# A change to a kernel

A Trainium2 kernel in raw Bass. Each change is traced through the code before it is run; then its result is given, and at the end why.

## The inputs

From the reference program:

~~~python
D_MODEL = 1024
BATCH = 1
SEQ = 512
DEPTH = 2
CHUNK = 64
Q_BLOCK = 128
N_MIXERS = 2
SB_HEADS = 16
SB_HEAD_DIM = D_MODEL // SB_HEADS
DIFF_HEADS = 8
DIFF_HEAD_DIM = D_MODEL // (2 * DIFF_HEADS)
DIFF_V_DIM = 2 * DIFF_HEAD_DIM
ROPE_THETA = 500000.0
ROT_DIM = DIFF_HEAD_DIM // 4
D_FF = -(-8 * D_MODEL // (3 * 256)) * 256
EPS = 1e-6
NEG_INF = -1e30
N_SB = (DEPTH + 1) // 2
N_DIFF = DEPTH // 2
DEPTH_2 = 1
NORM_EPS = 1e-6
POOL_WINDOWS = (2, 4, 8, 16)
POOL_GROUPS = 4
POOL_WIDTH = D_MODEL // 2
POOL_GROUP_DIM = POOL_WIDTH // POOL_GROUPS
ATTN_HEADS = 8
ATTN_HEAD_DIM = 64
ATTN_WIDTH = ATTN_HEADS * ATTN_HEAD_DIM
SSD_HEAD_DIM = 64
SSD_WIDTH = D_MODEL
SSD_HEADS = SSD_WIDTH // SSD_HEAD_DIM
SSD_GROUPS = 2
SSD_STATE = 128
SSD_CONV = 4
SSD_CHUNK = 128
SSD_CONV_CH = SSD_WIDTH + 2 * SSD_GROUPS * SSD_STATE
N_BRANCH = 3
FFN_DIM = 2816
FFN_CONV = 3
IN_TOTAL = sum(IN_SPLITS)
_drawn_inputs = setup_inputs
def setup_inputs(seed=0):
    out = dict(first_inputs(seed))
    for name, value in second_inputs(seed + 1).items():
        if name != "x":
            out[name + "_2"] = value
    return out
def setup_inputs(seed=0):
    import zlib
    import numpy as np
    out = dict(_drawn_inputs(seed))
    spreads = {}
    factors = {'q_norm': 4.804,
     'k_norm': 4.826,
     'lambda_k1': 175.104,
     'lambda_q2': 6.997,
     'lambda_k2': 8.0,
     'sub_norm': 4.884,
     'norm_mix_2': 4.574,
     'ssd_conv_b_2': 6.147,
     'ssd_norm_2': 23.5,
     'norm_ffn_2': 6.045,
     'ffn_conv_b_2': 6.19,
     'norm_final_2': 25.535,
     'lambda_q1': 64.0,
     'ssd_d_2': 64.0,
     'pool_scale_2': 2.715}
    for name, (base, spread) in spreads.items():
        noise = np.random.default_rng([zlib.crc32(name.encode()), seed]).standard_normal(out[name].shape)
        drawn = base * np.exp(spread * noise) if base else spread * noise
        out[name] = jnp.asarray(drawn.astype(out[name].dtype))
    for name, factor in factors.items():
        out[name] = (out[name] * factor).astype(out[name].dtype)
    return out
~~~

## The kernel

This version passes the check below. Parts that the changes do not touch are left out, as marked.

~~~python
import numpy as np
import concourse.bass as bass
from concourse import mybir
from contextlib import ExitStack
P = 128
SEQ = 512
DM = 1024
KT = DM // P
DFF = 2816
FT = DFF // P
NB = SEQ // P
HIDE = -float(2 ** 100)
EPS = 1e-6
LAM_INIT = 0.8 - 0.6 * float(np.exp(-0.3 * 1))
PI = 3.1415925
TWO_PI = (6.28125, 0.0019350051879882812, 3.0198673e-07)
# ... lines 17 to 23 stand in the diff
T_HALF_PI = T_EPS + 1
T_EXACT = T_HALF_PI + 1
T_COLS = T_EXACT + len(EXACT) * P
POOL_WINDOWS = (2, 4, 8, 16)
X_Q, X_F, X_Z, X_XS = 512, 2048, 2056, 3080
X_BC = X_XS + DM
X_DT, X_GATE = 4616, 4632
BC_TILES = (0, 2, 1, 3)
def shape_tables():
    k, q = np.arange(P)[:, None], np.arange(P)[None, :]
# ... lines 34 to 40 stand in the diff
        "hide_causal": HIDE * (q > k),
        "hide_ssd": HIDE * (k > q),
        "pick": k % 64 == q,
        "ones64": k // 64 == q // 64,
        "rope_swap": -1.0 * ((q % 64 < 8) & (k == q + 8)) + 1.0 * ((q % 64 >= 8) & (q % 64 < 16) & (k == q - 8)),
    }
    out = np.zeros((P, T_COLS), np.float32)
    for n, name in enumerate(TABLES):
        out[:, n * P:(n + 1) * P] = t[name]
    for n, name in enumerate(EXACT):
        out[:, T_EXACT + n * P:T_EXACT + (n + 1) * P] = t[name]
    for g, w in enumerate(POOL_WINDOWS):
        out[:, T_RC + 16 * g:T_RC + 16 * g + 16] = 1.0 / np.minimum(np.arange(16) + 1, w)
    inv = (np.float32(500000.0) ** (-np.arange(0, 16, 2, dtype=np.float32) / np.float32(16))).astype(np.float32)
    lane = np.arange(P) % 64
    out[:, T_FREQ] = np.where(lane < 16, inv[lane % 8], 0.0)
# ... lines 57 to 63 left out
class At:
    def __init__(self, first, reg=None, step=0):
        self.first, self.reg, self.step = first, reg, step
    def __add__(self, k):
        return At(self.first + k, self.reg, self.step)
    def of(self, times, plus=0):
        k = times * self.first + plus
        return k if self.reg is None else self.reg * (times * self.step) + k
    @property
    def slot(self):
        return self.first % 2
    def half(self):
        return At(self.first // 2, self.reg, self.step // 2)
    def ds(self, size=1):
        return bass.ds(self.of(size), size)
    def ds_from(self, first):
        return bass.ds(self.of(1, first), 1)
    def scale(self, m):
        return At(self.first * m, self.reg, self.step * m)
class Steps:
    def __init__(self, eng, sem, start):
        self.eng, self.sem, self.start, self.n = eng, sem, start, 0
    def did(self, ins):
        ins.then_inc(self.sem, 1)
        self.n += 1
    def settle(self):
        self.eng.wait_ge(self.sem, self.start.of(1, self.n))
# ... lines 91 to 100 left out
def three_blocks(nc, tables, x, positions, attn_norm, w_in, w_out, q_norm, k_norm, lambda_q1, lambda_k1,
# ... lines 102 to 108 left out
    U_POOL, U_FD, U_FOX, U_BC, U_SSD, U_MRG = 200, 204, 205, 217, 221, 237
# ... lines 110 to 112 left out
    V_POOL, V_FD, V_FOX, V_BC, V_SSD, V_MRG = 168, 172, 173, 185, 189, 205
    R_INIT, R_WO, R_DN = 0, [8, 24, 40], [16, 32, 48]
    G_AFTER_WO, G_AFTER_DN = [R_FNORM, R_FNORM + 8, R_FNORM2], [R_ANORM + 8, R_MNORM, R_FINAL]
    ctx = ExitStack()
    with ctx:
        def sem(name):
            return ctx.enter_context(nc.semaphore(name))
# ... lines 120 to 138 left out
        cols = fixed("cols", [P, 16])
# ... lines 140 to 143 left out
        def place(at):
            at = [arena0 + at]
            def new(name, shape, dt=f32):
                t = nc.alloc_sbuf_tensor_at(name, shape, dt, offset=at[0])
                at[0] += 4 * int(np.prod(shape[1:])) + 31 & ~31
                assert at[0] <= nc.sbuf_usable_end, (name, at[0], nc.sbuf_usable_end)
                return t
            return new
        new = place(0)
# ... lines 153 to 155 left out
        exact_in = new("exact_in", [P, len(EXACT) * P])
        lam_in, lam_prod, lam_sum = new("lam_in", [P, 4, 64]), new("lam_prod", [P, 2, 64]), new("lam_sum", [P, 2])
        new = place(0)
        o_hi = new("o_hi", [P, KT, SEQ], f32r)
        o_lo = new("o_lo", [P, KT, SEQ], f32r)
        qb = [new(f"qb{s}", [P, SEQ]) for s in range(2)]
        kb = [new(f"kb{s}", [P, SEQ]) for s in range(2)]
        vf = new("vf", [P, SEQ])
        vt = [new(f"vt{s}", [P, NB, P]) for s in range(2)]
# ... lines 165 to 175 stand in the diff
        diff = [new(f"diff{s}", [P, SEQ]) for s in range(2)]
        diffT = new("diffT", [P, NB, SEQ])
        dmax, dsum, dinv = (new(f"d{k}", [P, 2, 2]) for k in ("max", "sum", "inv"))
        o_raw, o_sq, o_rs, o_n = (new(f"o_{k}", [P, SEQ]) for k in ("raw", "sq", "rs", "n"))
        new = place(0)
# ... lines 181 to 183 left out
        new = place(48 * 1024)
        y_raw = new("y_raw", [P, KT, SEQ])
        new = place(64 * 1024)
        pad = [new(f"pad{s}", [P, 16 + SEQ]) for s in range(3)]
        pdev, pout = new("pdev", [P, SEQ]), new("pout", [P, SEQ])
        new = place(64 * 1024)
# ... lines 190 to 196 left out
        new = place(64 * 1024)
# ... lines 198 to 208 left out
        new = place(32 * 1024)
# ... lines 210 to 213 left out
        new = place(91 * 1024)
        fd_z, fd_l = new("fd_z", [48, SEQ]), new("fd_l", [48, SEQ])
        fd_0, fd_c = new("fd_0", [48, SEQ]), new("fd_c", [48, SEQ])
        new = place(99 * 1024)
        fprob += [new(f"fprob{s}", [P, SEQ]) for s in (2, 3)]
        new = place(103 * 1024)
        grs = [new(f"grs{g}", [P, SEQ]) for g in range(2)]
        new = place(107 * 1024)
        c_plus, c_minus = new("c_plus", [P, SEQ], f32r), new("c_minus", [P, SEQ], f32r)
        dtT = new("dtT", [P, 2, NB, 16])
        new = place(64 * 1024)
# ... lines 225 to 227 left out
        new = place(107 * 1024)
        g_sig.append(new("g_sig1", [P, SEQ]))
        m_sum = new("m_sum", [P, SEQ])
        new = place(64 * 1024)
        fin = new("fin", [P, KT, SEQ])
        out_tok = new("out_tok", [P, NB, DM])
        new = place(96 * 1024)
        cpad = [new(f"cpad{s}", [P, 2 + SEQ]) for s in range(2)]
        cout = [new(f"cout{s}", [P, SEQ]) for s in range(2)]
        new = place(0)
        gu_hi = new("gu_hi", [P, FT, SEQ], f32r)
        gu_lo = new("gu_lo", [P, FT, SEQ], f32r)
        gate = new("gate", [P, SEQ])
        gate_s = new("gate_s", [P, SEQ])
# ... lines 242 to 248 stand in the diff
            n = TABLES.index(name)
            return tab[:, n * P:(n + 1) * P]
        def table_r(name):
            n = EXACT.index(name)
            return exact[:, n * P:(n + 1) * P]
# ... lines 254 to 261 left out
        evac = sem("evac")
        vec_tr, vec_ready = sem("vec_tr"), sem("vec_ready")
# ... lines 264 to 271 left out
        sb_z, sb_soft_t, sb_soft, sb_exp_in = sem("sb_z"), sem("sb_soft_t"), sem("sb_soft"), sem("sb_exp_in")
        sb_w, sb_pv, sb_vtr, sb_vt, sb_o = sem("sb_w"), sem("sb_pv"), sem("sb_vtr"), sem("sb_vt"), sem("sb_o")
        df_z, df_max, df_p, df_mix = sem("df_z"), sem("df_max"), sem("df_p"), sem("df_mix")
        df_tr, df_copied, df_pv, df_vtr, df_vt = sem("df_tr"), sem("df_copied"), sem("df_pv"), sem("df_vtr"), sem("df_vt")
        df_sq, df_sum, df_rs, df_rot, df_qk = sem("df_sq"), sem("df_sum"), sem("df_rs"), sem("df_rot"), sem("df_qk")
        df_osq, df_osum, df_ors, df_o = sem("df_osq"), sem("df_osum"), sem("df_ors"), sem("df_o")
# ... lines 278 to 295 left out
        def _(sp):
# ... lines 297 to 300 left out
            def load(u, w, col, kt0=0, kts=KT):
                sp.wait_ge(lo_ready, u.of(1, 1))
                if kts == 4:
                    sp.sem_inc(sp_turn, 1)
                sp.dma_start(raw[u.slot][:, 0:kts, :], kview(w)[:, kt0:kt0 + kts, bass.ds(col, P)])\
                  .then_inc(raw_in[u.slot], 16)
# ... lines 307 to 368 left out
            if until == 3:
# ... lines 370 to 374 left out
                for c, x0, n, s_in in ((0, X_F, 8, fd_in), (32, X_DT, 16, raw_in[u.slot])):
                    sp.dma_start(raw[u.slot][:, :, c:c + n], kview(w2)[:, :, x0:x0 + n]).then_inc(s_in, 16)
# ... lines 377 to 396 left out
            sp.wait_ge(resid, 3 * (R_DN[until - 1] + 8))
            sp.dma_start(out.rearrange("o (k p) t -> p (o k) t", p=P), xT[:, :, :]).then_inc(stored, 16)
            sp.wait_ge(stored, 16)
# ... lines 400 to 407 stand in the diff
                act.activation(w_hi[u.slot][:, :, :], raw[u.slot][:, :, :], ACT.Copy).then_inc(hi_ready, 1)
            def squares(v, r):
                act.wait_ge(evac, v.of(1, 1 + CREDIT))
                act.wait_ge(sq_sums, r.of(1, 2))
                act.activation(sq[:, :], xt[r.slot][:, :], ACT.Square).then_inc(sq_ready, 1)
            def token_scale(n, u=None):
# ... lines 414 to 417 left out
                act.activation(rsB[:, :], misc[:, :], ACT.Ln, scale=1.0 / DM, bias=eps_col).then_inc(rs_ready, 1)
                act.wait_ge(rs_ready, 2 * n + 1)
                act.activation(rsB[:, :], rsB[:, :], ACT.Exp, scale=-0.5).then_inc(rs_ready, 1)
            def rotary_and_exps():
                act.wait_ge(prep, PREP_TURN)
                act.activation(sinT[:, :], turn[:, :], ACT.Sin).then_inc(prep_act, 1)
                act.activation(whole[:, :], turn[:, :], ACT.Abs).then_inc(prep_act, 1)
                act.wait_ge(prep_act, 2)
                act.activation(cosT[:, :], whole[:, :], ACT.Sin, scale=-1.0, bias=tab[:, T_HALF_PI:T_HALF_PI + 1])\
                   .then_inc(prep_act, 1)
                act.preload_act_table_set("natural_log_exp_and_others")
                act.wait_ge(prep, PREP_LAM)
# ... lines 430 to 466 stand in the diff
                    N = P * (i + 1)
                    act.wait_ge(df_max, n.of(12, 3 * i + 3))
                    for m in range(2):
                        act.activation(prob[i % 2][m][:, 0:N], S[2 * (i % 2) + m][:, 0:N], ACT.Exp,
                                       bias=dmax[:, i % 2, m:m + 1], accum_out=dsum[:, i % 2, m:m + 1]).then_inc(df_p, 1)
                def qk_square(n, j):
                    act.wait_ge(evac, n.of(3, v0 + j + 1 + CREDIT))
                    act.activation(q_sq[:, :], q_raw[:, :], ACT.Square).then_inc(df_sq, 1)
                def qk_scale(n, j):
                    act.wait_ge(df_sum, n.of(2, j + 1))
                    act.activation(q_rs[:, :], (ob, S[0])[j][:, :], ACT.Ln, scale=1.0 / 64, bias=eps_col).then_inc(df_rs, 1)
                    act.wait_ge(df_rs, n.of(4, 2 * j + 1))
                    act.activation(q_rs[:, :], q_rs[:, :], ACT.Exp, scale=-0.5).then_inc(df_rs, 1)
                def out_norm(n):
# ... lines 481 to 483 left out
                    act.activation(o_rs[:, :], ob[:, :], ACT.Ln, scale=1.0 / P, bias=eps_col).then_inc(df_ors, 1)
                    act.wait_ge(df_ors, n.of(2, 2))
                    act.activation(o_rs[:, :], o_rs[:, :], ACT.Exp, scale=-0.5).then_inc(df_ors, 1)
                def head(n, last):
                    u = n.scale(3) + (u0 + 3)
                    hi(u + 1 if not last else At(u0 + 3 * KT + 1))
                    exps(n, 0)
                    exps(n, 1)
                    if not last:
                        qk_square(n + 1, 0)
                        hi(u + 2)
                    exps(n, 2)
                    exps(n, 3)
                    if not last:
                        qk_scale(n + 1, 0)
                        qk_square(n + 1, 1)
                        hi(u + 3)
                        qk_scale(n + 1, 1)
                    out_norm(n)
# ... lines 503 to 518 left out
            def swiglu(u0, v0):
                def one(f, last, first=False):
# ... lines 521 to 523 left out
                    act.wait_ge(evac, f.scale(2).of(1, v0 + 1 + CREDIT))
# ... lines 525 to 528 left out
            def forget_and_dt():
# ... lines 530 to 532 left out
                act.activation(fd_l[:, :], fd_z[:, :], ACT.Abs).then_inc(fd_soft, 1)
                act.wait_ge(fd_soft, 1)
                act.activation(fd_l[:, :], fd_l[:, :], ACT.Exp, scale=-1.0).then_inc(fd_soft, 1)
                act.wait_ge(fd_soft, 2)
                act.activation(fd_l[:, :], fd_l[:, :], ACT.Ln, bias=1.0).then_inc(fd_soft, 1)
                hi(At(U_FOX + 2))
                act.wait_ge(fd_step, FD_SUMS)
                for c in range(NB):
                    act.activation(fd_l[32:48, P * c:P * c + P], fd_c[32:48, P * c:P * c + P], ACT.Exp, scale=-1.0,
                                   bias=fd_c[32:48, P * c + P - 1:P * c + P]).then_inc(fd_dec, 1)
            def forgetting():
                def exps(H, i):
                    N = P * (i + 1)
                    act.wait_ge(fx_max, 8 * H + 2 * i + 2)
# ... lines 547 to 566 left out
            def ssd():
# ... lines 568 to 570 left out
                def silu_z(n):
                    act.wait_ge(evac, V_SSD + 2 * n + 2 + CREDIT)
                    act.activation(zs[n % 2][:, :], z_raw[:, :], ACT.Silu).then_inc(sd_z, 1)
                def group_scale(g):
                    act.wait_ge(sd_gs, 4 * g + 4)
                    act.activation(grs[g][:, :], S[3][:, :], ACT.Ln, scale=1.0 / 512, bias=eps_col).then_inc(sd_grs, 1)
                    act.wait_ge(sd_grs, 2 * g + 1)
                    act.activation(grs[g][:, :], grs[g][:, :], ACT.Exp, scale=-0.5).then_inc(sd_grs, 1)
# ... lines 579 to 601 left out
            def merge():
                def one(f, last, first=False):
                    for b in range(3):
# ... lines 605 to 607 left out
                        act.wait_ge(evac, f.of(6, V_MRG + 2 * b + 1 + CREDIT))
# ... lines 609 to 625 left out
            for f in range(KT):
# ... lines 627 to 630 left out
                if f == 0:
                    act.wait_ge(vec_ready, 1)
# ... lines 633 to 671 left out
        def _(dve):
            dve.sem_inc(evac, CREDIT)
            dve.sem_inc(lo_ready, CREDIT)
            dve.sem_inc(sq_sums, 1 + KT)
            for one_ahead in (sb_o, mg_step):
                dve.sem_inc(one_ahead, 1)
# ... lines 678 to 680 left out
            def split(u):
                dve.wait_ge(hi_ready, u.of(1, 1))
                dve.tensor_tensor(w_lo[u.slot][:, :, :], raw[u.slot][:, :, :], w_hi[u.slot][:, :, :].bitcast(f32),
                                  ALU.subtract).then_inc(lo_ready, 1)
            def residual_tile(v, u, f, r, gain, last):
# ... lines 686 to 690 left out
                dve.tensor_tensor(xt[r.slot][:, :], lin[v.slot][:, :], x_f, ALU.add).then_inc(evac, 1)
                dve.wait_ge(evac, v.of(1, LIN0))
# ... lines 693 to 697 left out
                if not last:
                    dve.wait_ge(sq_ready, r.of(1, 1 + CREDIT))
                    dve.wait_ge(sq_sums, r.of(1, 2))
                    dve.tensor_tensor(sq_sum[:, :], sq_sum[:, :], sq[:, :], ALU.add).then_inc(sq_sums, 1)
            def residual(v0, u0, r0, gain, per=1):
# ... lines 703 to 705 left out
                def one(f, last):
                    u = f.scale(per) + u0
                    end = last and u0 + per * (KT - 1) == UNITS - 1
                    if per == 3:
                        split(u)
                        if not end:
                            split(u + 1)
                    residual_tile(f + v0, u, f, f + r0, gain, last)
                    if not end:
                        split(u + 2)
                by_two(dve, KT, one)
            def stick_breaking(u0, v0):
                def qkv_tile(n, j):
                    v = n.scale(3) + (v0 + j)
                    leave(v, n.scale(3) + (u0 + j))
                    dst = (qb[n.slot], kb[n.slot], vf)[j]
                    dve.scalar_tensor_tensor(dst[:, :], lin[v.slot][:, :], 0.125 if j == 0 else 1.0, rsB[:, :],
                                             ALU.mult, ALU.mult).then_inc(evac, 1)
                def values(n):
# ... lines 725 to 762 stand in the diff
                dve.wait_ge(rs_ready, 2)
# ... lines 764 to 774 stand in the diff
                    s = Steps(dve, df_max, n.scale(12) + 3 * i)
                    dve.wait_ge(df_z, n.of(4, i + 1))
                    for m in range(2):
                        s.did(dve.tensor_reduce(dmax[:, i % 2, m:m + 1], S[2 * (i % 2) + m][:, 0:P * (i + 1)], AX.X, ALU.max))
                    s.settle()
                    s.did(dve.tensor_scalar(dmax[:, i % 2, :], dmax[:, i % 2, :], -1.0, None, ALU.mult))
                def mix(n, i):
                    N, c = P * (i + 1), i % 2
                    s = Steps(dve, df_mix, n.scale(16) + 4 * i)
# ... lines 784 to 786 left out
                    s.did(dve.tensor_scalar(dinv[:, c, 1:2], dinv[:, c, 1:2], cols[:, C_NLAM:C_NLAM + 1], None, ALU.mult))
                    s.settle()
                    s.did(dve.tensor_scalar(prob[c][1][:, 0:N], prob[c][1][:, 0:N], dinv[:, c, 1:2], None, ALU.mult))
# ... lines 790 to 792 left out
                def keep_turned(n, i):
                    if i == 0:
                        dve.wait_ge(df_pv, n.of(1, 1))
# ... lines 796 to 798 left out
                def qkv_tile(n, j):
# ... lines 800 to 804 left out
                    dve.tensor_tensor(dst[:, :], lin[v.slot][:, :], rsB[:, :], ALU.mult).then_inc(evac, 1)
# ... lines 806 to 821 left out
                def values(n):
                    dve.wait_ge(df_vtr, n.of(1, 1))
                    dve.tensor_copy(vt[n.slot][:, :, :], misc[:, :].rearrange("p (b c) -> p b c", b=NB)).then_inc(df_vt, 1)
                def take_output(n):
                    s = Steps(dve, df_o, n.scale(4))
                    dve.wait_ge(df_pv, n.of(1, 2))
                    s.did(dve.tensor_copy(o_raw[:, :], ob[:, :]))
                def output(n):
                    s = Steps(dve, df_o, n.scale(4) + 1)
                    dve.wait_ge(df_ors, n.of(2, 3))
                    s.did(dve.scalar_tensor_tensor(o_n[:, :], o_raw[:, :], cols[:, C_SUB:C_SUB + 1], o_rs[:, :], ALU.mult, ALU.mult))
                    s.settle()
                    s.did(dve.tensor_scalar(o_hi[:, n.ds(), :], o_n[:, :], 1.0, None, ALU.mult))
                    s.settle()
                    s.did(dve.tensor_tensor(o_lo[:, n.ds(), :], o_n[:, :], o_hi[:, n.ds(), :].bitcast(f32), ALU.subtract))
                def head(n, last):
                    u = n.scale(3) + (u0 + 3)
                    maxima(n, 0)
                    maxima(n, 1)
                    split(u + 1)
                    mix(n, 0)
                    mix(n, 1)
                    if not last:
                        qkv_tile(n + 1, 0)
                    keep_turned(n, 0)
                    maxima(n, 2)
                    keep_turned(n, 1)
                    maxima(n, 3)
                    if not last:
                        split(u + 2)
                    mix(n, 2)
                    mix(n, 3)
                    if not last:
                        qk_gain(n + 1, 0)
                        qkv_tile(n + 1, 1)
                        qk_turn(n + 1, 0)
                    keep_turned(n, 2)
                    keep_turned(n, 3)
                    if not last:
                        qk_gain(n + 1, 1)
                        qk_turn(n + 1, 1)
                        split(u + 3)
                    take_output(n)
                    if not last:
                        qkv_tile(n + 1, 2)
                        values(n + 1)
                    output(n)
# ... lines 869 to 879 left out
            def swiglu(layer, u0, v0):
                def one(f, last):
# ... lines 882 to 884 left out
                    dve.tensor_tensor(gate[:, :], lin[v.slot][:, :], rsB[:, :], ALU.mult).then_inc(evac, 1)
                    split(u + 2)
                    leave(v + 1, u + 1)
                    dve.tensor_tensor(up[:, :], lin[(v + 1).slot][:, :], rsB[:, :], ALU.mult).then_inc(evac, 1)
                    dve.wait_ge(evac, (v + 1).of(1, LIN0))
# ... lines 890 to 974 left out
            def forgetting():
# ... lines 976 to 983 left out
                def normal(H, i):
                    N = P * (i + 1)
# ... lines 986 to 999 left out
                for n in range(4):
                    u = U_FOX + 3 * (n + 1)
                    for a in range(2):
                        H = 2 * n + a
# ... lines 1004 to 1128 left out
            def merge():
                def one(f, last, post=(), first=False):
                    s = Steps(dve, mg_step, f.scale(4) + 1)
                    v0, u0 = f.scale(6) + V_MRG, f.scale(6) + U_MRG
# ... lines 1133 to 1159 left out
            def conv_swiglu(u0, v0):
# ... lines 1161 to 1163 left out
                def one(f, last):
                    for j in range(2):
# ... lines 1166 to 1168 left out
                        dve.tensor_tensor(cpad[j][:, 2:], lin[v.slot][:, :], rsB[:, :], ALU.mult).then_inc(evac, 1)
                        dve.wait_ge(evac, v.of(1, LIN0))
# ... lines 1171 to 1213 left out
            def finish_preparing():
                dve.wait_ge(vec_tr, 4)
                dve.tensor_copy(vec[:, 16:R_ALL], ob[:, 16:R_ALL]).then_inc(vec_ready, 1)
                dve.wait_ge(vec_ready, 2)
# ... lines 1218 to 1230 left out
            def h_lo_tile(f):
                if f == 0:
                    dve.wait_ge(vec_ready, 1)
                dve.wait_ge(x_hi, f + 1)
                dve.wait_ge(x_kept, f + 1)
                dve.scalar_tensor_tensor(h_lo[:, f, :], xT[:, f, :], vec[:, R_ANORM + f:R_ANORM + f + 1],
                                         h_hi[:, f, :].bitcast(f32), ALU.mult, ALU.subtract).then_inc(resid, 3)
            for f in range(KT):
                dve.wait_ge(x_tr, f + 1)
                dve.tensor_copy(xT[:, f, :], S[f % 4][:, :]).then_inc(x_kept, 1)
                if f == 0:
                    dve.wait_ge(vec_tr, 1)
                    dve.tensor_copy(vec[:, 0:16], ob[:, 0:16]).then_inc(vec_ready, 1)
# ... lines 1244 to 1267 left out
                conv_swiglu(U_FF[2], V_FF[2])
                residual(V_DN[2], U_DN[2] + 2, R_DN[2], G_AFTER_DN[2], 3)
                final()
# ... lines 1271 to 1278 stand in the diff
                for part in parts:
                    if part == 0:
                        pe.wait_ge(hi_ready, u.of(1, 1))
                        if first:
                            pe.wait_ge(evac, v.of(1, 1))
                    if part == 2:
                        pe.wait_ge(lo_ready, u.of(1, 1 + CREDIT))
                    for k in ks:
                        if late and part < 2 and k == kts - 1:
                            pe.wait_ge(late[0], late[1 + part])
                        ins = pe.matmul(acc, (wh, wh, wl)[part][:, k, :], (hi, lo, hi)[part][:, k0 + k, :],
                                        start=first and part == 0 and k == 0, stop=last and part == 2 and k == kts - 1)
                if 2 in parts and ks[-1] == kts - 1:
                    ins.then_inc(lin_done, 1)
            def sum_squares(r0):
                pe.wait_ge(sq_sums, r0 + KT + 1)
                pe.matmul(misc[:, :], table("ones"), sq_sum[:, :], start=True, stop=False)
                pe.wait_ge(sq_ready, r0 + KT + CREDIT)
                pe.matmul(misc[:, :], table("ones"), sq[:, :], start=False, stop=True).then_inc(ss_done, 1)
# ... lines 1298 to 1333 stand in the diff
                    for b in range(NB):
                        ins = pe.transpose(misc[:, b * P:(b + 1) * P], vf[:, b * P:(b + 1) * P], table("ident"))
                    ins.then_inc(sb_vtr, 1)
# ... lines 1337 to 1369 stand in the diff
                def scores(n, i):
                    N = P * (i + 1)
                    if i >= 2:
                        pe.wait_ge(df_p, n.of(8, 2 * (i - 1)))
                    for m in range(2):
                        rows_, dst = slice(64 * m, 64 * m + 64), S[2 * (i % 2) + m]
                        pe.matmul(dst[:, 0:N], qb[n.slot][rows_, P * i:P * i + P], kb[n.slot][rows_, 0:N], start=True, stop=True)
                    for m in range(2):
                        ins = pe.matmul(S[2 * (i % 2) + m][:, P * i:N], table_r("ident"), table_r("hide_diff"), start=False,
                                        stop=True, skip_group_check=True)
                    ins.then_inc(df_z, 1)
# ... lines 1381 to 1387 left out
                def qk_sum(n, j, ahead=True):
# ... lines 1389 to 1391 left out
                    pe.matmul((ob, S[0])[j][:, :], table("ones64"), q_sq[:, :], start=True, stop=True).then_inc(df_sum, 1)
                def qk_swap(n, j):
                    pe.wait_ge(df_qk, n.of(8, 4 * j + 1))
                    pe.matmul((ob, S[0])[j][:, :], table("rope_swap"), q_n[:, :], start=True, stop=True).then_inc(df_rot, 1)
                def weigh(n, last):
                    pe.wait_ge(df_copied, n.of(4, 4))
                    if not last:
                        pe.wait_ge(df_qk, n.of(8, 12))
                    pe.wait_ge(df_vt, n.of(1, 1))
                    for j in range(NB):
                        ins = pe.matmul(ob[:, P * j:SEQ], vt[n.slot][:, j, :], diffT[:, j, P * j:SEQ], start=j == 0, stop=j == NB - 1)
                    ins.then_inc(df_pv, 1)
                def turn_values(n, v_at):
                    pe.wait_ge(evac, v_at)
# ... lines 1406 to 1408 left out
                def out_sum(n):
                    pe.wait_ge(df_osq, n.of(1, 1))
                    pe.matmul(ob[:, :], table("ones"), o_sq[:, :], start=True, stop=True).then_inc(df_osum, 1)
                def linear(n, j, parts=(0, 1, 2), late=None):
                    product(n.scale(3) + (u0 + j), n.scale(3) + (v0 + j), h_hi, h_lo, parts=parts, late=late)
                def head(n, last):
                    pe.wait_ge(df_qk, n.of(8, 8))
                    scores(n, 0)
                    scores(n, 1)
                    if not last:
                        linear(n + 1, 0)
                    else:
                        pe.wait_ge(df_o, n.of(4))
                        begin_out(1, 0, (0, 1, 2))
                    pe.wait_ge(df_vt, n.of(1, 1))
                    turn_diff(n, 0)
                    scores(n, 2)
                    turn_diff(n, 1)
                    scores(n, 3)
                    if not last:
                        pe.wait_ge(df_ors, n.of(2, 1))
                        qk_sum(n + 1, 0)
                        linear(n + 1, 1)
                        qk_swap(n + 1, 0)
                    else:
                        begin_out(1, 1, (0, 1))
                    turn_diff(n, 2)
                    if not last:
                        linear(n + 1, 2, (0,))
                        qk_sum(n + 1, 1)
                    turn_diff(n, 3)
                    if not last:
                        linear(n + 1, 2, (1,))
                        qk_swap(n + 1, 1)
                    if last:
                        pe.wait_ge(df_ors, n.of(2, 1))
                    weigh(n, last)
                    if not last:
                        linear(n + 1, 2, (2,))
                    else:
                        begin_out(1, 1, (2,))
                    out_sum(n)
                    if not last:
                        turn_values(n + 1, n.of(3, v0 + 6 + CREDIT))
# ... lines 1453 to 1481 left out
            def pooling(late):
                def mix(g):
                    pe.wait_ge(pl_step, pooled(g))
                    pe.matmul(ob[:, :], pmix[:, g, :], pdev[:, :], start=True, stop=True).then_inc(pl_mix, 1)
# ... lines 1486 to 1493 left out
            def forgetting():
                def linear(n, j, parts=(0, 1, 2)):
                    product(At(U_FOX + 3 * n + j), At(V_FOX + 3 * n + j), h_hi, h_lo, parts=parts)
# ... lines 1497 to 1501 left out
                def scores(n, a, i):
                    N, h = P * (i + 1), 2 * n + a
                    pick = table_r("pick")[:, h:h + 1]
                    pe.matmul(S[i][:, 0:N], c_plus[:, P * i:N], pick.to_broadcast([P, N]), start=False, stop=True,
                              skip_group_check=True)
                    pe.matmul(S[i][:, 0:N], pick.to_broadcast([P, P]), c_minus[:, 0:N], start=False, stop=True,
                              skip_group_check=True)
                    pe.matmul(S[i][:, P * i:N], table_r("ident"), table_r("hide_causal"), start=False, stop=True,
                              skip_group_check=True).then_inc(fx_z, 1)
                def products(n, a):
                    r, h = slice(64 * a, 64 * a + 64), 2 * n + a
                    for i in range(NB):
                        N = P * (i + 1)
# ... lines 1515 to 1521 left out
                def weigh(n, a):
                    H, k = 2 * n + a, slice(64 * a, 64 * a + 64)
                    pe.wait_ge(fx_copied, 4 * H + 4)
                    if a == 0:
                        pe.wait_ge(fx_o, 2 * n)
                    pe.wait_ge(fx_vt, n + 1)
                    for j in range(NB):
                        ins = pe.matmul(ob[k, P * j:SEQ], fvt[n % 2][:, j, k], fprobT[:, j, P * j:SEQ], start=j == 0, stop=j == NB - 1)
                    ins.then_inc(fx_pv, 1)
# ... lines 1531 to 1581 left out
            def ssd():
# ... lines 1583 to 1589 left out
                for n in range(KT):
# ... lines 1591 to 1595 left out
                    for a in range(2):
                        e = 2 * n + a
                        pick = table_r("pick")[:, 32 + e:33 + e]
                        pe.matmul(S[a][:, :], pick.to_broadcast([P, P]), c_plus[:, :], start=True, stop=True).then_inc(sd_dec, 1)
# ... lines 1600 to 1602 left out
                    for a in range(2):
                        e = 2 * n + a
                        pick = table_r("pick")[:, 32 + e:33 + e]
                        pe.wait_ge(sd_E, 2 * n + a + 1)
                        for c in range(NB):
                            k = slice(P * c, P * c + P)
                            pe.matmul(S[a][:, k], c_minus[:, k], pick.to_broadcast([P, P]), start=False, stop=True,
                                      skip_group_check=True)
                            ins = pe.matmul(S[a][:, k], table_r("ident"), table_r("hide_ssd"), start=False, stop=True,
                                            skip_group_check=True)
# ... lines 1613 to 1656 left out
            def x_squares(f):
                pe.wait_ge(sq_ready, f + 1 + CREDIT)
                pe.matmul(misc[:, :], table("ones"), (sq, sq_sum)[f % 2][:, :], start=f == 0, stop=f == KT - 1).then_inc(x_sq, 1)
            pe.wait_ge(tab_in, 32)
            pe.transpose(ob[:, 0:16], rows[0][0:16, :], table("ident")[0:16, 0:16]).then_inc(vec_tr, 1)
# ... lines 1662 to 1674 left out
            pe.wait_ge(vec_ready, 1)
            for n, m in enumerate((P, P, 51)):
                pe.transpose(ob[:, n * P:n * P + m], rows[n][0:m, :], table("ident")[0:m, 0:m]).then_inc(vec_tr, 1)
# ... lines 1678 to 1694 left out
            if until == 3:
# ... lines 1696 to 1706 left out
                g = 3 * FT * 3
                pe.wait_ge(ff_step, g - 3)
                residual(U_DN[2], V_DN[2], gu_hi, gu_lo, ff_parts, (ff_step, g - 1, g))
                sum_squares(R_DN[2])
# ... lines 1711 to 1716 stand in the diff
        "lambda_k2", "sub_norm", "ffn_norm", "w_gate", "w_up", "w_down", "norm_mix_2", "w_in_2", "pool_mix_2",
        "pool_scale_2", "f_bias_2", "ssd_conv_w_2", "ssd_conv_b_2", "ssd_dt_bias_2", "ssd_a_log_2", "ssd_d_2",
        "ssd_norm_2", "p_pool_2", "p_attn_2", "p_ssd_2", "w_out_2", "norm_ffn_2", "ffn_up_2", "ffn_conv_w_2",
        "ffn_conv_b_2", "ffn_down_2", "norm_final_2"]
# ... lines 1721 to 1738 left out
~~~

## The check

Each version is built for the chip and then run in the instruction-level simulator with its race detector on. The run must end, and the outputs must be finite and agree with the reference within bounds. A version can fail by a data race, a semaphore race, a deadlock, NaN or inf, wrong values, a read of memory that it has not written, or a refusal by the build. The simulator fills memory that was never written with NaN and refuses most reads of bytes that still belong to an earlier tile. The race detector takes semaphore waits and drains, with what follows from them, as order. Queue order serves between TensorE's matmuls and transposes, except in the row-tile case below; on another engine it does not order a compute instruction's write after an earlier compute instruction's read, whatever the distance. It also counts as data races, when nothing orders them, two engines on one PSUM bank and 32-partition quadrant, reads included; two matmuls from different row tiles of one tiling mode into one bank and quadrant; and two Pool instructions in which different Q7 cores both read or both write the same 16 partitions, the cores being counted from each operand's start partition. A wait on an engine's compute instruction covers its earlier compute instructions. Most reads of SBUF or PSUM bytes last written under another tensor's name are refused, padding included.

## Change 1, to the kernel above

~~~diff
--- before.py
+++ after.py
@@ -17,7 +17,7 @@
 ROUND = 12582912.0
 CREDIT = 2
 TABLES = ["ident", "ones", "ones64", "rope_swap"]
-EXACT = ["ident", "neg_from", "neg_ones", "hide_sb", "hide_diff", "hide_causal", "hide_ssd", "pick"]
+EXACT = ["ident", "neg_from", "neg_before", "hide_sb", "hide_diff", "hide_causal", "hide_ssd", "pick"]
 T_RC = len(TABLES) * P
 T_FREQ = T_RC + 4 * 16
 T_EPS = T_FREQ + 1
@@ -34,7 +34,7 @@
     t = {
         "ident": k == q,
         "neg_from": -1.0 * (k >= q),
-        "neg_ones": -np.ones((P, P)),
+        "neg_before": -1.0 * (k < q),
         "ones": np.ones((P, P)),
         "hide_sb": HIDE * (k >= q),
         "hide_diff": HIDE * (q // 64 > k // 64),
@@ -165,11 +165,11 @@
         mix0 = 32 * 1024 + 14 * 1024
         SPAN = [SEQ - P * j for j in range(NB)]
         OFF = [0, 512, 896, 1152]
-        soft_t = new("soft_t", [P, sum(SPAN)])
-        soft = new("soft", [P, sum(SPAN)])
-        soft_hi = new("soft_hi", [P, sum(SPAN)], f32r)
-        soft_lo = new("soft_lo", [P, sum(SPAN)], f32r)
-        wgt = new("wgt", [P, sum(SPAN)])
+        soft_t = new("soft_t", [P, 2, sum(SPAN)])
+        soft = new("soft", [P, 2, sum(SPAN)])
+        soft_hi = new("soft_hi", [P, 2, sum(SPAN)], f32r)
+        soft_lo = new("soft_lo", [P, 2, sum(SPAN)], f32r)
+        wgt = new("wgt", [P, 2, sum(SPAN)])
         new = place(mix0)
         q_raw, q_sq, q_rs, q_n, q_c = (new(f"q_{k}", [P, SEQ]) for k in ("raw", "sq", "rs", "n", "c"))
         prob = [[new(f"prob{s}{m}", [P, SEQ]) for m in range(2)] for s in range(2)]
@@ -242,7 +242,8 @@
         up = new("up", [P, SEQ])
         gu = new("gu", [P, SEQ])
         lin = [ctx.enter_context(nc.psum_tensor(f"lin{s}", [P, SEQ], f32)) for s in range(2)]
-        S = [ctx.enter_context(nc.psum_tensor(f"S{s}", [P, SEQ], f32)) for s in range(4)]
+        S2 = [ctx.enter_context(nc.psum_tensor(f"S{s}", [P, 2, SEQ], f32)) for s in range(2)]
+        S = [S2[s // 2][:, s % 2, :] for s in range(4)]
         ob = ctx.enter_context(nc.psum_tensor("ob", [P, SEQ], f32))
         misc = ctx.enter_context(nc.psum_tensor("misc", [P, SEQ], f32))
         def table(name):
@@ -400,8 +401,8 @@
         @block.scalar
         def _(act):
             act.sem_inc(sq_ready, CREDIT)
-            for one_ahead in (sb_w, df_ors):
-                act.sem_inc(one_ahead, 1)
+            act.sem_inc(sb_w, CREDIT)
+            act.sem_inc(df_ors, 1)
             def hi(u):
                 act.wait_ge(raw_in[u.slot], u.half().of(16, 16))
                 act.wait_ge(lin_done, u.of(1, 1))
@@ -430,37 +431,38 @@
                 act.activation(lam_sum[:, :], lam_sum[:, :], ACT.Exp).then_inc(prep_act, 1)
                 act.activation(cols[32:48, C_A:C_A + 1], cols[32:48, C_A:C_A + 1], ACT.Exp).then_inc(prep_act, 1)
             def stick_breaking(u0):
-                def head(n, a):
-                    H = n.scale(2) + a
-                    for idx, j in enumerate((3, 2, 1, 0)):
-                        t = soft_t[:, OFF[j]:OFF[j] + SPAN[j]]
-                        act.wait_ge(sb_z, H.of(4, idx + 1))
-                        act.activation(t, S[j][:, 0:SPAN[j]], ACT.Abs).then_inc(sb_soft_t, 1)
-                        act.wait_ge(sb_soft_t, H.of(12, 3 * idx + 1))
-                        act.activation(t, t, ACT.Exp, scale=-1.0).then_inc(sb_soft_t, 1)
-                        act.wait_ge(sb_soft_t, H.of(12, 3 * idx + 2))
-                        act.activation(t, t, ACT.Ln, bias=1.0).then_inc(sb_soft_t, 1)
-                def weights(n, a):
-                    H = n.scale(2) + a
-                    act.wait_ge(sb_pv, H.of(1, 1))
-                    for idx, j in enumerate((0, 1, 2, 3)):
-                        act.wait_ge(sb_exp_in, H.of(4, idx + 1))
-                        act.activation(wgt[:, OFF[j]:OFF[j] + SPAN[j]], S[j][:, 0:SPAN[j]], ACT.Exp).then_inc(sb_w, 1)
+                def soften(n, g):
+                    t, j = n.scale(4) + g, NB - 1 - g
+                    soft_j = soft_t[:, :, OFF[j]:OFF[j] + SPAN[j]]
+                    act.wait_ge(sb_z, t.of(1, 1))
+                    act.activation(soft_j, S2[g % 2][:, :, 0:SPAN[j]], ACT.Abs).then_inc(sb_soft_t, 1)
+                    act.wait_ge(sb_soft_t, t.of(3, 1))
+                    act.activation(soft_j, soft_j, ACT.Exp, scale=-1.0).then_inc(sb_soft_t, 1)
+                    act.wait_ge(sb_soft_t, t.of(3, 2))
+                    act.activation(soft_j, soft_j, ACT.Ln, bias=1.0).then_inc(sb_soft_t, 1)
+                def weights(n, g):
+                    t, j = n.scale(4) + g, NB - 1 - g
+                    act.wait_ge(sb_exp_in, t.of(1, 1))
+                    act.activation(wgt[:, :, OFF[j]:OFF[j] + SPAN[j]], S2[g % 2][:, :, 0:SPAN[j]], ACT.Exp).then_inc(sb_w, 1)
                 def pair(n, last):
                     u = n.scale(3) + (u0 + 3)
-                    head(n, 0)
+                    soften(n, 1)
+                    weights(n, 0)
+                    hi(u + 1)
+                    soften(n, 2)
+                    weights(n, 1)
                     if not last:
                         hi(u + 2)
-                    weights(n, 0)
-                    head(n, 1)
+                    soften(n, 3)
+                    weights(n, 2)
                     if not last:
                         hi(u + 3)
-                        hi(u + 4)
-                    weights(n, 1)
+                        soften(n + 1, 0)
+                    weights(n, 3)
                 hi(At(u0 + 2))
                 rotary_and_exps()
                 hi(At(u0 + 3))
-                hi(At(u0 + 4))
+                soften(At(0), 0)
                 by_two(act, KT, pair)
             def differential(u0, v0):
                 def exps(n, i):
@@ -725,38 +727,44 @@
                     dve.wait_ge(sb_vtr, n.of(1, 1))
                     dve.tensor_copy(vt[n.slot][:, :, :], misc[:, :].rearrange("p (b c) -> p b c", b=NB))\
                        .then_inc(sb_vt, 1)
-                def softplus(n, a):
-                    H = n.scale(2) + a
-                    s = Steps(dve, sb_soft, H.scale(12))
-                    for idx, j in enumerate((3, 2, 1, 0)):
-                        blk = slice(OFF[j], OFF[j] + SPAN[j])
-                        dve.wait_ge(sb_soft_t, H.of(12, 3 * idx + 3))
-                        s.did(dve.scalar_tensor_tensor(soft[:, blk], S[j][:, 0:SPAN[j]], 0.0, soft_t[:, blk], ALU.max, ALU.add))
+                def softplus(n, g):
+                    j = NB - 1 - g
+                    N, blk = SPAN[j], slice(OFF[j], OFF[j] + SPAN[j])
+                    s = Steps(dve, sb_soft, n.scale(SB_SOFT[NB]) + SB_SOFT[g])
+                    dve.wait_ge(sb_soft_t, (n.scale(4) + g).of(3, 3))
+                    s.did(dve.scalar_tensor_tensor(soft[:, :, blk], S2[g % 2][:, :, 0:N], 0.0, soft_t[:, :, blk], ALU.max, ALU.add))
+                    s.settle()
+                    if g:
+                        later = slice(OFF[j] + P, OFF[j] + N)
+                        s.did(dve.tensor_tensor(soft[:, :, later], soft[:, :, later],
+                                                soft[:, :, OFF[j + 1]:OFF[j + 1] + SPAN[j + 1]], ALU.add))
                         s.settle()
-                        s.did(dve.tensor_scalar(soft_hi[:, blk], soft[:, blk], 1.0, None, ALU.mult))
-                        s.settle()
-                        s.did(dve.tensor_tensor(soft_lo[:, blk], soft[:, blk], soft_hi[:, blk].bitcast(f32), ALU.subtract))
-                    assert s.n == 12
+                    s.did(dve.tensor_scalar(soft_hi[:, :, blk], soft[:, :, blk], 1.0, None, ALU.mult))
+                    s.settle()
+                    s.did(dve.tensor_tensor(soft_lo[:, :, blk], soft[:, :, blk], soft_hi[:, :, blk].bitcast(f32), ALU.subtract))
                 def output(n):
                     s = Steps(dve, sb_o, n.scale(2) + 1)
-                    dve.wait_ge(sb_pv, n.of(2, 3))
+                    dve.wait_ge(sb_pv, n.of(1, 1))
                     s.did(dve.tensor_scalar(o_hi[:, n.ds(), :], ob[:, :], 1.0, None, ALU.mult))
                     s.settle()
                     s.did(dve.tensor_tensor(o_lo[:, n.ds(), :], ob[:, :], o_hi[:, n.ds(), :].bitcast(f32), ALU.subtract))
                 def pair(n, last):
                     u = n.scale(3) + (u0 + 3)
-                    softplus(n, 0)
+                    softplus(n, 1)
+                    split(u + 1)
+                    softplus(n, 2)
                     if not last:
                         qkv_tile(n + 1, 0)
                         split(u + 2)
                         qkv_tile(n + 1, 1)
-                    softplus(n, 1)
-                    if not last:
+                    softplus(n, 3)
+                    if not last:
+                        split(u + 3)
+                        softplus(n + 1, 0)
                         qkv_tile(n + 1, 2)
-                        split(u + 3)
+                    output(n)
+                    if not last:
                         values(n + 1)
-                        split(u + 4)
-                    output(n)
                 split(At(u0))
                 split(At(u0 + 1))
                 prepare()
@@ -764,11 +772,11 @@
                 qkv_tile(At(0), 0)
                 split(At(u0 + 2))
                 qkv_tile(At(0), 1)
+                softplus(At(0), 0)
                 qkv_tile(At(0), 2)
                 values(At(0))
                 split(At(u0 + 3))
                 finish_preparing()
-                split(At(u0 + 4))
                 by_two(dve, KT, pair)
             def differential(u0, v0):
                 def maxima(n, i):
@@ -1271,8 +1279,7 @@
         @block.tensor
         def _(pe):
             pe.sem_inc(lin_done, CREDIT)
-            for one_ahead in (sb_pv, df_pv):
-                pe.sem_inc(one_ahead, 1)
+            pe.sem_inc(df_pv, 1)
             def product(u, v, hi, lo, k0=0, kts=KT, first=True, last=True, parts=(0, 1, 2), ks=None, late=None):
                 acc, wh, wl = lin[v.slot][:, :], w_hi[u.slot], w_lo[u.slot]
                 ks = range(kts) if ks is None else ks
@@ -1298,36 +1305,44 @@
             def begin_out(l, f, parts, rows=range(KT - 1)):
                 product(At(U_WO[l] + f), At(V_WO[l] + f), o_hi, o_lo, parts=parts, ks=rows)
             def stick_breaking(u0, v0, late):
-                def scores(n, a):
-                    H, rows_ = n.scale(2) + a, slice(64 * a, 64 * a + 64)
-                    pe.wait_ge(sb_w, H.of(4, 1))
-                    for j in (3, 2, 1, 0):
-                        pe.matmul(S[j][:, 0:SPAN[j]], kb[n.slot][rows_, P * j:P * j + P], qb[n.slot][rows_, P * j:SEQ],
+                def scores(n, g):
+                    j = NB - 1 - g
+                    pe.wait_ge(evac, n.of(3, v0 + 2 + CREDIT))
+                    pe.wait_ge(sb_w, (n.scale(4) + g).of(1, 1))
+                    for a in range(2):
+                        k = slice(64 * a, 64 * a + 64)
+                        pe.matmul(S2[g % 2][:, a, 0:SPAN[j]], kb[n.slot][k, P * j:P * j + P], qb[n.slot][k, P * j:SEQ],
                                   start=True, stop=True)
-                    for j in (3, 2, 1, 0):
-                        pe.matmul(S[j][:, 0:P], table_r("ident"), table_r("hide_sb"), start=False, stop=True,
-                                  skip_group_check=True).then_inc(sb_z, 1)
-                def exponents(n, a):
-                    pe.wait_ge(sb_soft, (n.scale(2) + a).of(12, 12))
-                    for j in range(NB):
+                    for a in range(2):
+                        ins = pe.matmul(S2[g % 2][:, a, 0:P], table_r("ident"), table_r("hide_sb"), start=False, stop=True,
+                                        skip_group_check=True)
+                    ins.then_inc(sb_z, 1)
+                def exponents(n, g):
+                    j = NB - 1 - g
+                    pe.wait_ge(sb_soft, n.of(SB_SOFT[NB], SB_SOFT[g + 1]))
+                    for a in range(2):
                         for part in (soft_hi, soft_lo):
-                            ins = pe.matmul(S[j][:, 0:SPAN[j]], table_r("neg_from"), part[:, OFF[j]:OFF[j] + SPAN[j]],
-                                      start=False, stop=True, skip_group_check=True)
-                        for j2 in range(j + 1, NB):
+                            ins = pe.matmul(S2[g % 2][:, a, 0:SPAN[j]], table_r("neg_from"), part[:, a, OFF[j]:OFF[j] + SPAN[j]],
+                                            start=False, stop=True, skip_group_check=True)
+                    if g:
+                        for a in range(2):
                             for part in (soft_hi, soft_lo):
-                                ins = pe.matmul(S[j][:, P * (j2 - j):SPAN[j]], table_r("neg_ones"),
-                                                part[:, OFF[j2]:OFF[j2] + SPAN[j2]], start=False, stop=True, skip_group_check=True)
-                        ins.then_inc(sb_exp_in, 1)
-                def weigh(n, a):
-                    H, cols = n.scale(2) + a, slice(64 * a, 64 * a + 64)
-                    if a == 0:
+                                ins = pe.matmul(S2[g % 2][:, a, P:SPAN[j]], table_r("neg_before"),
+                                                part[:, a, OFF[j + 1]:OFF[j + 1] + SPAN[j + 1]],
+                                                start=False, stop=True, skip_group_check=True)
+                    ins.then_inc(sb_exp_in, 1)
+                def weigh(n, g):
+                    j = NB - 1 - g
+                    if g == 0:
                         pe.wait_ge(sb_o, n.of(2, 1))
                         pe.wait_ge(sb_vt, n.of(1, 1))
-                    pe.wait_ge(sb_w, H.of(4, 5))
-                    for j in range(NB):
-                        ins = pe.matmul(ob[cols, P * j:SEQ], vt[n.slot][:, j, cols], wgt[:, OFF[j]:OFF[j] + SPAN[j]],
-                                        start=j == 0, stop=j == NB - 1)
-                    ins.then_inc(sb_pv, 1)
+                    pe.wait_ge(sb_w, (n.scale(4) + g).of(1, 1 + CREDIT))
+                    for a in range(2):
+                        cols = slice(64 * a, 64 * a + 64)
+                        ins = pe.matmul(ob[cols, P * j:SEQ], vt[n.slot][:, j, cols], wgt[:, a, OFF[j]:OFF[j] + SPAN[j]],
+                                        start=g == 0, stop=g == NB - 1, skip_group_check=True)
+                    if g == NB - 1:
+                        ins.then_inc(sb_pv, 1)
                 def turn_values(n):
                     pe.wait_ge(evac, n.of(3, v0 + 3 + CREDIT))
                     pe.wait_ge(sb_vt, n.of(1))
@@ -1337,33 +1352,42 @@
                 def linear(n, j, parts=(0, 1, 2), late=None):
                     product(n.scale(3) + (u0 + j), n.scale(3) + (v0 + j), h_hi, h_lo, parts=parts, late=late)
                 def pair(n, last):
-                    pe.wait_ge(evac, n.of(3, v0 + 2 + CREDIT))
-                    scores(n, 0)
-                    if not last:
-                        linear(n + 1, 0)
-                        linear(n + 1, 1, (0,))
-                    else:
-                        pe.wait_ge(sb_o, n.of(2, 1))
-                        begin_out(0, 0, (0, 1, 2))
+                    def fill(j, parts):
+                        if not last:
+                            linear(n + 1, j, parts)
+                        elif j < 2:
+                            if j == 0 and 0 in parts:
+                                pe.wait_ge(sb_o, n.of(2, 1))
+                            begin_out(0, j, parts)
                     exponents(n, 0)
-                    if not last:
-                        linear(n + 1, 1, (1,))
-                    else:
-                        begin_out(0, 1, (0,))
+                    fill(0, (0,))
                     weigh(n, 0)
-                    scores(n, 1)
-                    if not last:
-                        linear(n + 1, 1, (2,))
-                        linear(n + 1, 2)
-                    else:
-                        begin_out(0, 1, (1, 2))
+                    scores(n, 2)
+                    fill(0, (1, 2))
                     exponents(n, 1)
-                    if not last:
+                    fill(1, (0,))
+                    weigh(n, 1)
+                    scores(n, 3)
+                    fill(1, (1, 2))
+                    exponents(n, 2)
+                    fill(2, (0,))
+                    weigh(n, 2)
+                    if not last:
+                        scores(n + 1, 0)
+                    fill(2, (1,))
+                    exponents(n, 3)
+                    fill(2, (2,))
+                    weigh(n, 3)
+                    if not last:
+                        scores(n + 1, 1)
                         turn_values(n + 1)
-                    weigh(n, 1)
                 linear(At(0), 0, late=late)
                 linear(At(0), 1)
-                linear(At(0), 2)
+                linear(At(0), 2, (0,))
+                scores(At(0), 0)
+                linear(At(0), 2, (1,))
+                scores(At(0), 1)
+                linear(At(0), 2, (2,))
                 turn_values(At(0))
                 by_two(pe, KT, pair)
             def differential(u0, v0, late):
@@ -1711,6 +1735,7 @@
                 final()
 ROWS_IN, SETUPS = 16, 11
 FD_SUMS, FD_ALL = 21, 22
+SB_SOFT = (0, 3, 7, 11, 15)
 FFCV = 4 * 12
 PREP_TURN, PREP_LAM = 8, 10
 _INS = ["x", "positions", "attn_norm", "w_in", "w_out", "q_norm", "k_norm", "lambda_q1", "lambda_k1", "lambda_q2",
~~~

### Trace

1. The hunks, in order.
 - EXACT swaps `neg_ones` for `neg_before`; the table count stays 8.
 - `soft_t`, `soft`, `soft_hi`, `soft_lo` and `wgt` become [P, 2, 1280].
 - PSUM: four `S` tensors become two two-bank `S2`, with `S` as views.
 - ACT: `sb_w` is credited 2; `soften` and `weights` work per (n, g), and `soften(At(0), 0)` is in the prologue.
 - DVE: `softplus` works per (n, g) with running sums. `softplus(At(0), 0)` now stands before `qkv_tile(At(0), 2)`, `values` and `finish_preparing()`.
 - PE: the `sb_pv` credit goes; `scores`, `exponents` and `weigh` work per g, two scores are in the prologue, and `pair` is reordered.
 - `SB_SOFT = (0, 3, 7, 11, 15)`.

2. Is the new algebra right? For k block j, `soft` becomes own_j + cum_{j+1}. The `neg_from` matmul gives minus the sum over k >= m of both terms. `neg_before` on block j+1, at columns P:SPAN[j], adds minus the sum over k < m of cum_{j+1}. Together they give own_j for k >= m plus all of cum_{j+1}, which is what the old `neg_ones` loop built. `later` has SPAN[j]-128 = SPAN[j+1] columns, so the shapes agree (g=1: 256-128 = 128).

3. Space: the SPAN sum is 1280, so a buffer is 10240 B and five are 51200 B. They start at 46 KiB (32 KiB of `o_*`, then 14 KiB of `qb`, `kb`, `vf`, `vt`) and end at 96 KiB. Other places printed start at 107 KiB and hold more, so the limit is not reached. The addresses of the preparation buffers are left out.

4. Does `weigh` accumulate correctly in `ob`? g=0 has `start=True` on columns 384:512 and clears the bits of the whole bank in the two quadrants of `cols`. g=1 writes 256:512: 256:384 overwrites, 384:512 adds. g=3 covers 0:512. Head a=1 is in the other two quadrants. The Trainium skill's PSUM page gives exactly this clearing rule per bank and quadrant. The sums come out right.

5. `S2` reuse: `scores(n, 2)` at n=0 waits `sb_w` >= 3, which is credit 2 plus `weights(0, 0)`. The DVE read of `S2[0]` is covered by `exponents(0, 0)` waiting on `sb_soft` >= 3. `scores(1, 0)` waits 5, meaning `weights(0, 2)`; `scores(1, 1)` waits 6, meaning `weights(0, 3)`. For n=7 the waits are 29 to 32 and match. The two row tiles a=0 and a=1 write different banks. No conflict is found here.

6. `sb_soft` counts: g=0 gives 3, each other g 4, total 15, as in `SB_SOFT`. For n=1, g=0 starts at 15 and PE waits 18. `sb_soft_t` gives 3 per step, and `t.of(3, 3)` is met after Ln. `sb_pv` counts one per n; `output(n)` waits n+1. `wgt` block g is rewritten only after `sb_exp_in` of the next n, which PE posts after `weigh(n, g)`. All agree.

7. Units: the ACT prologue stops at `hi(u0+3)`, and pair n does u0+3n+4, +5, +6. The last pair (n=7) does only u0+25, where the old code also stopped. DVE splits match. `scores(n + 1, 0)` waits `evac` for two qkv tiles, which DVE makes between `softplus(n, 2)` and `softplus(n, 3)`. PE has issued `linear(n+1, 0)` and `(n+1, 1)` by then. No cycle appears.

8. `ob` at the start. PE transposes vector rows there: `pe.transpose(ob[:, n * P:n * P + m], ...)` reaches columns 0:307. DVE reads them in `finish_preparing`: `dve.wait_ge(vec_tr, 4)`, then `dve.tensor_copy(vec[:, 16:R_ALL], ob[:, 16:R_ALL])`. What orders the first `weigh` behind that read? In the old order `finish_preparing()` came before every `softplus`, so the `sb_soft` >= 12 wait covered it. Now `softplus(At(0), 0)` precedes it on DVE.

9. The waits of PE up to `weigh(0, 0)`:
 - `exponents(0, 0)` waits `sb_soft` >= 3, given by `softplus(0, 0)`, before `finish_preparing`.
 - `fill(0, (0,))` is product part 0 only: it waits `hi_ready` for u0+3, and `evac` >= v0+4, which is qkv tile 1. The `lo_ready` wait of part 2 comes after `weigh`.
 - `sb_o` >= 1 is the initial credit.
 - `sb_vt` >= 1 is `values(At(0))`, before `split(u0+3)` and `finish_preparing`.
 - `sb_w` >= 3 is ACT's `weights(0, 0)`. Before it ACT waits `sb_exp_in` >= 1 and, in `soften(0, 1)`, `sb_z` >= 2, both from PE.
 None covers the `ob` read.

10. Could a left-out line order it? ACT's preparation ends before `hi(u0+3)`. DVE's `split(u0+3)` waits for that and stands before `finish_preparing`, so an ACT wait on the latter up to there would deadlock. PE's part before `stick_breaking` likewise cannot wait for it: `qkv_tile` on DVE needs PE's first linears. `turn_values(At(0))` precedes `values`, hence also precedes it. Everything between is printed. `vec_ready` 2 is waited for by none of those lines.

11. The conflict: `weigh(0, 0)` writes `ob[0:64, 384:512]` and `ob[64:128, 384:512]`, while DVE reads `ob[:, 16:R_ALL]`. R_ALL is about 307, so the columns are disjoint, but `ob` is one bank and all four quadrants are shared. The Trainium skill's PSUM page says a TensorE write against a VectorE read in one bank and quadrant collides even at disjoint columns, and the check counts it. From `weigh(0, 1)` on, `sb_soft` >= 7 comes from after `finish_preparing`, so only the first `weigh` is exposed.

12. Weighing: the algebra, semaphore counts and later reuse close. The preparation read of `ob` and the first `weigh` have no path between them on any schedule. Whether they overlap in time or not, the detector has no order to find. The forecast is a data race on the `ob` bank, early in the stick-breaking phase.

Verdict before the run: it fails with a data race (chance of passing: 7 in 100).

### Result

The version failed with a data race.

~~~text
PsumBankConflict: PSUM bank conflict (core 0): PE WRITE(ob) and the earlier DVE READ(ob) both use PSUM bank 6, partitions 0-31, and nothing orders them: the earlier instruction is DVE instruction #40 and engine PE is only synchronized with DVE instructions through #38.
Prior Instruction I-2975 : DVE TensorCopy wait:S[vec_tr]>=4 out=[dt.float32@vec_60_set+16:[[308, 128], [1, 291]]] in=[dt.float32@ob_set+16:[[512, 128], [1, 291]]]  update:S[vec_ready]++1
Current Instruction I-6696 :  PE Matmult wait:S[sb_w]>=R[PE_tmp_6693] out=[dt.float32@ob_set+384:[[512, 64], [1, 128]]] in=[dt.float32@wgt_95_set+1152:[[2560, 128], [1, 128]], dt.float32@vt0_89_set+384:[[512, 128], [1, 64]]] start_tensor_calc=True stop_tensor_calc=False tile_size=(128, 64) tile_position=(0, 0) 
~~~

## Trying a fix

Steps 8 to 11 found this fault. DVE #40 is the `ob` to `vec` copy behind `vec_tr` >= 4; the PE write is `weigh(0, 0)` at `ob` column 384, synchronized only through #38. A repair must make PE wait for `vec_ready` >= 2 first; that keeps the early `softplus(At(0), 0)`.

~~~diff
--- before.py
+++ after.py
@@ -1390,4 +1390,5 @@
                 linear(At(0), 2, (2,))
                 turn_values(At(0))
+                pe.wait_ge(vec_ready, 2)
                 by_two(pe, KT, pair)
             def differential(u0, v0, late):
~~~

The second `vec_ready` increment sits on the copy itself, so the wait orders every `weigh` behind the read. It should not deadlock: before the copy DVE needs only both prologue scores' predecessors, the three linears and `turn_values(At(0))`, all issued before the wait, and `vec_tr` from earlier. No count or space changes. The remaining risk is a second fault in later pairs or at the hand-over to the residual, where lines are left out. Chance of passing: 86 in 100.

The patched version passed the check.

The pass confirms that the wait closes the reported conflict and that no second fault shows in the simulator; the patched version was not run on a chip. It cures the fault. It orders a little more than the fault needs: `exponents(0, 0)` and `fill(0, (0,))` now wait too, though neither writes `ob`. The forecast's "A repair must" is too strict: any order that puts the first `weigh` behind the copy would do, such as the same wait placed in `weigh` before its first write. The forecast's "DVE needs only" is false: `softplus(At(0), 0)` also needs ACT's `soften`, hence `scores(At(0), 0)` itself, and `split(At(u0 + 3))` needs ACT's `hi`. PE issues that `scores` before the added wait, and the run shows that no deadlock arises.

## Why change 1 failed

The deciding rule is that a TensorE write and a VectorE read in one PSUM bank and 32-partition quadrant need an order even where their bytes are disjoint. It stands in the check and on the Trainium skill's PSUM page.

Before the change, the wait for twelve `sb_soft` steps, all made after `finish_preparing()`, protected the read.

On a chip the same page makes an actual overlap a `PSUM_COLLISION` with wrong read data, here in the vector rows. Whether the two would meet in time was not measured.

The trace in hindsight. The forecast of the change was right. Steps 8 and 9 decided it, with step 11 supplying the bank rule. "R_ALL is about 307" is exact: 16 + 291 = 307.

Step 10 reasoned around left-out lines, and its "Everything between is printed" leans on `by_two`, whose body is not shown. The message settles that no hidden wait covers the read. The patched version settles, for the simulator, the doubts about the algebra, the `S2` reuse and the counts.

To carry over. When the first step of a new phase is hoisted above leftover preparation on one engine, check whether a semaphore count from that phase was also what ordered another engine's first access to a PSUM bank and quadrant after the preparation's last access to it, disjoint columns included.
